# Output epilogue: the first row tile's second-half residual moved to the Vector engine, with its semaphores reworked and spacer tensors placed around the weight rings

A Trainium2 kernel in raw Bass, reviewed for correctness before it was run.

## The reference

~~~python
import math
import jax, jax.numpy as jnp
from jax import lax
import numpy as np
D_MODEL = 1024
BATCH = 1
SEQ = 256
DEPTH = 1
HEAD_DIM = 64
FOX_HEADS = 8
MOBA_HEADS = 8
FOX_WIDTH = FOX_HEADS * HEAD_DIM
MOBA_WIDTH = MOBA_HEADS * HEAD_DIM
MIX_WIDTH = FOX_WIDTH + MOBA_WIDTH
IN_WIDTH = 4 * FOX_WIDTH + FOX_HEADS + 4 * MOBA_WIDTH
FOX_Q_BLOCK = 128
MOBA_BLOCK = 256
MOBA_TOPK = 3
MOBA_Q_CHUNK = 16
RMS_EPS = 1e-6
kernel_name = "hybrid_fox_moba_block"
def rms_norm(x, g):
    xf = x.astype(jnp.float32)
    y = xf * lax.rsqrt(jnp.mean(xf * xf, axis=-1, keepdims=True) + RMS_EPS)
    return (y * g.astype(jnp.float32)).astype(x.dtype)
def alibi_slopes(n_heads):
    return jnp.asarray(2.0 ** (-8.0 * np.arange(1, n_heads + 1) / n_heads), dtype=jnp.float32)
def split_heads(t, n_heads):
    b, s, _ = t.shape
    return t.reshape(b, s, n_heads, HEAD_DIM).transpose(0, 2, 1, 3)
def merge_heads(t):
    b, h, s, d = t.shape
    return t.transpose(0, 2, 1, 3).reshape(b, s, h * d)
def fox_attention(q, k, v, log_f):
    S = q.shape[2]
    F = jnp.cumsum(log_f, axis=-1)
    scale = HEAD_DIM ** -0.5
    outs = []
    for start in range(0, S, FOX_Q_BLOCK):
        end = start + FOX_Q_BLOCK
        qb = q[:, :, start:end]
        kb = k[:, :, :end]
        vb = v[:, :, :end]
        logits = jnp.einsum('bhtd,bhsd->bhts', qb, kb, preferred_element_type=jnp.float32) * scale
        logits = logits + F[:, :, start:end, None] - F[:, :, None, :end]
        t_pos = jnp.arange(start, end)[:, None]
        s_pos = jnp.arange(end)[None, :]
        logits = jnp.where(s_pos <= t_pos, logits, -jnp.inf)
        p = jax.nn.softmax(logits, axis=-1)
        outs.append(jnp.einsum('bhts,bhsd->bhtd', p.astype(v.dtype), vb))
    return jnp.concatenate(outs, axis=2)
def moba_attention(q, k, v, slopes):
    B, H, S, d = q.shape
    nb = -(-S // MOBA_BLOCK)
    pad = nb * MOBA_BLOCK - S
    kp = jnp.pad(k, ((0, 0), (0, 0), (0, pad), (0, 0)))
    vp = jnp.pad(v, ((0, 0), (0, 0), (0, pad), (0, 0)))
    kblk = kp.reshape(B, H, nb, MOBA_BLOCK, d)
    vblk = vp.reshape(B, H, nb, MOBA_BLOCK, d)
    kmean = jnp.mean(kblk.astype(jnp.float32), axis=3)
    n_sel = min(MOBA_TOPK, nb - 1)
    scale = HEAD_DIM ** -0.5
    n_chunks = S // MOBA_Q_CHUNK
    b_idx = jnp.arange(B)[:, None, None, None]
    h_idx = jnp.arange(H)[None, :, None, None]
    blk_ids = jnp.arange(nb)
    in_blk = jnp.arange(MOBA_BLOCK)
    def chunk_fn(c):
        start = c * MOBA_Q_CHUNK
        qc = lax.dynamic_slice_in_dim(q, start, MOBA_Q_CHUNK, axis=2)
        t_pos = start + jnp.arange(MOBA_Q_CHUNK)
        qblk = start // MOBA_BLOCK
        own_start = qblk * MOBA_BLOCK
        k_own = lax.dynamic_slice_in_dim(kp, own_start, MOBA_BLOCK, axis=2)
        v_own = lax.dynamic_slice_in_dim(vp, own_start, MOBA_BLOCK, axis=2)
        s_own = own_start + in_blk
        dist_own = (t_pos[:, None] - s_own[None, :]).astype(jnp.float32)
        lg_own = jnp.einsum('bhqd,bhkd->bhqk', qc, k_own, preferred_element_type=jnp.float32) * scale
        lg_own = lg_own - slopes[:, None, None] * dist_own
        lg_own = jnp.where(s_own[None, :] <= t_pos[:, None], lg_own, -jnp.inf)
        if n_sel == 0:
            p_own = jax.nn.softmax(lg_own, axis=-1)
            return jnp.einsum('bhqk,bhkd->bhqd', p_own.astype(v.dtype), v_own)
        gate = jnp.einsum('bhqd,bhnd->bhqn', qc.astype(jnp.float32), kmean)
        gate = jnp.where(blk_ids < qblk, gate, -jnp.inf)
        _, sel = lax.top_k(gate, n_sel)
        sel_valid = sel < qblk
        k_sel = kblk[b_idx, h_idx, sel]
        v_sel = vblk[b_idx, h_idx, sel]
        s_sel = sel[..., None] * MOBA_BLOCK + in_blk
        dist_sel = (t_pos[None, None, :, None, None] - s_sel).astype(jnp.float32)
        lg_sel = jnp.einsum('bhqd,bhqnkd->bhqnk', qc, k_sel, preferred_element_type=jnp.float32) * scale
        lg_sel = lg_sel - slopes[None, :, None, None, None] * dist_sel
        lg_sel = jnp.where(sel_valid[..., None], lg_sel, -jnp.inf)
        lg_sel = lg_sel.reshape(B, H, MOBA_Q_CHUNK, n_sel * MOBA_BLOCK)
        p = jax.nn.softmax(jnp.concatenate([lg_sel, lg_own], axis=-1), axis=-1).astype(v.dtype)
        p_sel = p[..., :n_sel * MOBA_BLOCK].reshape(B, H, MOBA_Q_CHUNK, n_sel, MOBA_BLOCK)
        p_own = p[..., n_sel * MOBA_BLOCK:]
        return (jnp.einsum('bhqnk,bhqnkd->bhqd', p_sel, v_sel)
                + jnp.einsum('bhqk,bhkd->bhqd', p_own, v_own))
    outs = lax.map(chunk_fn, jnp.arange(n_chunks))
    return outs.transpose(1, 2, 0, 3, 4).reshape(B, H, S, d)
def setup_inputs(seed: int = 0) -> dict:
    key = jax.random.key(seed)
    kx, k1, k2, k3, k4, k5 = jax.random.split(key, 6)
    x = jax.random.normal(kx, (BATCH, SEQ, D_MODEL), jnp.float32)
    norm_pre_g = 1.0 + 0.02 * jax.random.normal(k1, (DEPTH, D_MODEL), jnp.float32)
    w_in = jax.random.normal(k2, (DEPTH, D_MODEL, IN_WIDTH), jnp.float32) * D_MODEL ** -0.5
    fox_forget_b = jax.random.uniform(k3, (DEPTH, FOX_HEADS), jnp.float32, minval=1.0, maxval=5.0)
    w_out = jax.random.normal(k4, (DEPTH, MIX_WIDTH, D_MODEL), jnp.float32) * MIX_WIDTH ** -0.5
    norm_post_g = 1.0 + 0.02 * jax.random.normal(k5, (DEPTH, D_MODEL), jnp.float32)
    return {"x": x, "norm_pre_g": norm_pre_g, "w_in": w_in, "fox_forget_b": fox_forget_b,
            "w_out": w_out, "norm_post_g": norm_post_g}
def reference(x, norm_pre_g, w_in, fox_forget_b, w_out, norm_post_g):
    sizes = [FOX_WIDTH] * 4 + [FOX_HEADS] + [MOBA_WIDTH] * 4
    offsets = [int(o) for o in np.cumsum(sizes)[:-1]]
    slopes = alibi_slopes(MOBA_HEADS)
    for layer in range(DEPTH):
        h = rms_norm(x, norm_pre_g[layer])
        proj = jnp.einsum('bsd,de->bse', h, w_in[layer])
        q_a, k_a, v_a, g_a, f_a, q_b, k_b, v_b, g_b = jnp.split(proj, offsets, axis=-1)
        log_f = jax.nn.log_sigmoid((f_a + fox_forget_b[layer]).astype(jnp.float32))
        y_a = fox_attention(split_heads(q_a, FOX_HEADS), split_heads(k_a, FOX_HEADS),
                            split_heads(v_a, FOX_HEADS), log_f.transpose(0, 2, 1))
        y_a = merge_heads(y_a) * jax.nn.silu(g_a)
        y_b = moba_attention(split_heads(q_b, MOBA_HEADS), split_heads(k_b, MOBA_HEADS),
                             split_heads(v_b, MOBA_HEADS), slopes)
        y_b = merge_heads(y_b) * jax.nn.silu(g_b)
        y = jnp.einsum('bse,ed->bsd', jnp.concatenate([y_a, y_b], axis=-1), w_out[layer])
        x = x + rms_norm(y, norm_post_g[layer])
    return x
_drawn_inputs = setup_inputs
def setup_inputs(seed=0):
    import zlib
    import numpy as np
    out = dict(_drawn_inputs(seed))
    spreads = {}
    factors = {}
    for name, (base, spread) in spreads.items():
        noise = np.random.default_rng([zlib.crc32(name.encode()), seed]).standard_normal(out[name].shape)
        drawn = base * np.exp(spread * noise) if base else spread * noise
        out[name] = __import__('jax').numpy.asarray(drawn.astype(out[name].dtype))
    for name, factor in factors.items():
        out[name] = (out[name] * factor).astype(out[name].dtype)
    return out
~~~

## The kernel before

This version passed the check below.

Parts that the change does not touch are left out, as marked.

~~~python
from contextlib import ExitStack
import concourse.bass as bass
from concourse import mybir
F32 = mybir.dt.float32
F32R = mybir.dt.float32r
ALU = mybir.AluOpType
ACT = mybir.ActivationFunctionType
P = 128
SEQ = 256
D_MODEL = 1024
HEAD_DIM = 64
HEADS = 8
KT = D_MODEL // P
TT = SEQ // P
PAIRS = 2 * HEADS // 2
FOX_PAIRS = HEADS // 2
QUADS = PAIRS // 2
HALF = D_MODEL // 2
UNIT = 1024
V_UNITS = KT
V_WIDTH = D_MODEL + HEADS
V_PITCH = 1056
V_GROUPS = ((0, HALF), (HALF, HALF + SEQ), (HALF + SEQ, V_WIDTH))
PIECES = (((0, SEQ), (SEQ, HALF), (HALF, HALF + SEQ), (HALF + SEQ, V_WIDTH)), ((0, HALF), (HALF, V_WIDTH)),
          ((0, HALF), (HALF, V_WIDTH)))
PIECED = len(PIECES)
PIECES_BEFORE = (0, 3, 4)
G_UNITS, QK_UNITS = PAIRS, 2 * PAIRS
UNITS = V_UNITS + G_UNITS + QK_UNITS
QK_0 = V_UNITS + G_UNITS
RING = 4
OUT_OWN = 4
OUT_BEHIND = (V_UNITS + 3, V_UNITS + 5, V_UNITS + 11, V_UNITS + 13)
EPS = 1e-6
SCALE = HEAD_DIM ** -0.5
MASKED = -1e32
PARTS = ("hi", "lo")
X_LOADS = ((0, 1), (1, 2), (2, 3), (3, 4), (4, 6), (6, 8))
WARM_UP = 8
N_CONST = 3
PASSES = ((0, 0), (0, 1), (1, 0))
V_PASSES = ((0, 0), (1, 0), (0, 1))
NB = P + SEQ
def hybrid_layer(nc, xt, x, g_pre, w_units, w_f, f_bias, w_out, g_post, out):
    ctx = ExitStack()
    def sb(name, shape, dt=F32):
        return ctx.enter_context(nc.sbuf_tensor(name, shape, dt))
    def sem(name):
        return ctx.enter_context(nc.semaphore(name))
    def slope(n):
        return 2.0 ** (-8.0 * (n + 1) / HEADS)
    with ctx:
        x_t = sb("x_t", [P, KT, SEQ])
        xg = [sb(f"xg_{n}", [P, KT, SEQ], F32R) for n in PARTS]
        h32 = sb("h32", [P, KT, SEQ])
        h = [sb(f"h_{n}", [P, KT, SEQ], F32R) for n in PARTS]
        squares = sb("squares", [P, KT, SEQ])
        gpre_col = sb("gpre_col", [P, KT])
        gpost_row = sb("gpost_row", [P, D_MODEL])
        wf = sb("wf", [P, KT, HEADS])
        row_ssq = sb("row_ssq", [P, HEADS])
        raw = sb("raw", [P, RING, V_PITCH])
        w = [sb(f"w_{n}", [P, RING, V_PITCH], F32R) for n in PARTS]
        wo = [sb(f"wo_{n}", [P, OUT_OWN, D_MODEL], F32R) for n in PARTS]
        v = sb("v", [P, TT, 2 * HEADS, 2, HEAD_DIM], F32R)
        q = [sb(f"q_{n}", [P, 4, SEQ], F32R) for n in PARTS]
        k = [sb(f"k_{n}", [P, 2, SEQ], F32R) for n in PARTS]
        bias = sb("bias", [P, 4, P])
        probs = sb("probs", [P, 4, NB])
        p_t0 = [sb(f"p_t0_{n}", [P, 4, SEQ], F32R) for n in PARTS]
        p_t1 = [sb(f"p_t1_{n}", [P, 4, P], F32R) for n in PARTS]
        gate = sb("gate", [P, PAIRS, SEQ])
        y_parts = sb("y_parts", [P, 4, SEQ])
        ident = sb("ident", [P, P])
        ones = sb("ones", [P, P])
        causal = sb("causal", [P, P])
        dist = sb("dist", [P, SEQ])
        q_scale = sb("q_scale", [P, PAIRS - FOX_PAIRS])
        rrow = sb("rrow", [P, SEQ])
        ms = sb("ms", [P, TT])
        root = sb("root", [P, TT])
        rstd = sb("rstd", [P, TT])
        newton = sb("newton", [P, 2, TT])
        neg_max = sb("neg_max", [P, 8])
        row_sum = sb("row_sum", [P, 8])
        row_inv = sb("row_inv", [P, 8])
        out_sq = sb("out_sq", [P, 5])
        out_ms = sb("out_ms", [P, 3])
        out_half = sb("out_half", [P, TT])
        eps_col = sb("eps_col", [P, 1])
        fb_row = sb("fb_row", [P, HEADS])
        forget = sb("forget", [P, 4, TT, HEADS])
        y = xg
        diag = bias[:, 0:TT, :]
        y32, y_cross = y_parts[:, 0:2, :], y_parts[:, 2:4, :]
        raw_out = [y_parts[:, :, :].rearrange("p a n -> p (a n)"), gpost_row[:, :]]
        decay = squares
        x_nat = x_t[:, :, :].rearrange("p a b -> p (a b)").rearrange("p (t d) -> p t d", t=TT)
        decay_row = probs[0:HEADS, 0, 0:SEQ]
        ones_row = probs[0:HEADS, 1, 0:SEQ]
        junk = squares[:, :, :].rearrange("p a b -> p (a b)").rearrange("p (t d) -> p t d", t=TT)
        x_rows = h32[:, :, :].rearrange("p a b -> p (a b)").rearrange("p (t d) -> p t d", t=TT)
        y_post = x_rows
        decay_dram = nc.dram_tensor("decay_rows_scratch", (HEADS, SEQ), F32, kind="Internal").ap()
        unit_banks = [ctx.enter_context(nc.psum_tensor(f"bank{b}", [P, HALF], F32)) for b in range(2)]
        s_banks = ctx.enter_context(nc.psum_tensor("score_banks", [P, 4, HALF], F32))
        t_banks = ctx.enter_context(nc.psum_tensor("value_banks", [P, 2, HALF], F32))
        bank = ([b[:, :] for b in unit_banks] + [s_banks[:, a, :] for a in range(4)] + [t_banks[:, n, :] for n in range(2)])
        v_banks = [[bank[2 + len(V_GROUPS) * t + c] for c in range(len(V_GROUPS))] for t in range(TT)]
        warm_ps, rrow_ps, f_ps = bank[0], bank[1], bank[2]
        s_ps = s_banks[:, :, 0:NB]
# ... lines 112 to 114 left out
        pt1_ps = [bank[b][:, :].rearrange("p (a n) -> p a n", a=4) for b in (1, 0, 0, 3)]
        out_groups = [(0, slice(0, HALF), bank[1][:, :]), (0, slice(HALF, D_MODEL), bank[2][:, :]),
                      (1, slice(0, HALF), bank[0][:, :]), (1, slice(HALF, HALF + SEQ), bank[4][:, 0:SEQ]),
                      (1, slice(HALF + SEQ, D_MODEL), bank[5][:, 0:SEQ])]
        head_rows = [slice(0, HEAD_DIM), slice(HEAD_DIM, P)]
        s_g_in, s_fb_in = sem("g_pre_in"), sem("f_bias_in")
# ... lines 121 to 125 left out
        s_raw_out_in = [sem(f"raw_out_in{s}") for s in range(2)]
        s_hi, s_lo = sem("unit_hi"), sem("unit_lo")
        s_piece_hi, s_piece_lo = sem("unit_piece_hi"), sem("unit_piece_lo")
        s_used = sem("unit_used")
        s_ohi, s_olo = sem("out_unit_hi"), sem("out_unit_lo")
        s_pool, s_dve = sem("pool_chain"), sem("dve_chain")
        s_ones, s_const = sem("ones"), sem("constants")
        s_xghi, s_xglo = sem("xg_hi"), sem("xg_lo")
        s_xrows_in, s_ssq = [sem(f"x_rows_in{t}") for t in range(TT)], sem("row_squares")
        s_ms, s_log, s_inv_root, s_rstd = sem("mean_square"), sem("log_ready"), sem("inverse_root"), sem("rstd_ready")
        s_diag, s_rbc, s_rrow = sem("diag_ready"), sem("rstd_broadcast"), sem("rrow_ready")
        s_fabs, s_fexp, s_fln = sem("f_abs"), sem("f_exp"), sem("f_ln")
        s_flog, s_ftr = sem("log_forget"), sem("log_forget_transposed")
        s_decay, s_decay_st, s_decay_in = sem("decay_rows"), sem("decay_stored"), sem("decay_in")
        s_h32, s_hhi, s_hlo = sem("h32_ready"), sem("h_hi"), sem("h_lo")
        s_vhi, s_vlo = sem("v_hi"), sem("v_lo")
        s_gmul, s_gate = sem("gate_products"), sem("gates_ready")
        s_qhi, s_qlo = sem("q_hi"), sem("q_lo")
        s_khi, s_klo = sem("k_hi"), sem("k_lo")
        s_qk = sem("scores_ready")
        s_bias = sem("bias_ready")
        s_logits = sem("logits_ready")
        s_exp = sem("exp_done")
        s_inv, s_norm = sem("row_inv_ready"), sem("probs_normed")
        s_pt = sem("probs_transposed")
        s_pthi, s_ptlo = sem("pt_hi"), sem("pt_lo")
        s_pv = sem("pv_ready")
        s_ycross, s_ysum = sem("y_cross_ready"), sem("y_sum_ready")
        s_y, s_yhi, s_ylo = sem("y_ready"), sem("y_hi"), sem("y_lo")
        s_ylo_last = sem("last_y_lo")
        s_group = sem("out_group")
        s_osq, s_oms, s_olog = sem("out_squares"), sem("out_mean_square"), sem("out_log")
        s_ohalf, s_oinv = sem("out_minus_half"), sem("out_inverse_root")
        s_ypost, s_yscaled = sem("y_post_ready"), sem("y_post_scaled")
        s_fin = [[sem(f"fin_ready{t}{c}") for c in range(2)] for t in range(TT)]
        s_yscaled_last, s_last = sem("last_columns_scaled"), sem("fin_last_columns")
        s_stored = sem("stored")
        block = ctx.enter_context(nc.Block())
        @block.sync
        def _(sp):
            def load_x(c):
                lo, hi = X_LOADS[c]
                sp.dma_start(x_t[:, lo:hi, :], xt[:, lo:hi, :]).then_inc(s_x_in[c], 16)
            def load_values(u, lo, hi, landed):
                part = slice(u % 2 * HALF + lo % HALF, u % 2 * HALF + (hi - 1) % HALF + 1)
                units = slice(lo // HALF * (V_UNITS // 2) + u // 2, V_UNITS, V_UNITS // 2)
                n = 1 if hi <= HALF else 2 - lo // HALF
                sp.dma_start(raw[:, u % RING, lo:hi].rearrange("p (a c) -> p a c", a=n),
                             w_units[units, :, part][0:n].rearrange("a p c -> p a c")).then_inc(landed, 16)
            load_x(0)
            load_values(0, 0, SEQ, s_piece_in[0])
            load_values(0, SEQ, HALF, s_piece_in[1])
            load_values(0, HALF, D_MODEL, s_raw_in[0])
            load_x(1)
            load_values(1, 0, HALF, s_piece_in[2])
            load_values(1, HALF, D_MODEL, s_raw_in[1])
            for u in range(2, RING):
                load_x(u)
                load_values(u, 0, D_MODEL, s_raw_in[u])
            def load_unit(r, s):
                sp.wait_ge(s_lo, r * RING + s + 1 - RING)
                sp.dma_start(raw[:, s, 0:UNIT], w_units[r * RING + s]).then_inc(s_raw_in[s], 16)
            def load_out_unit(j):
                if j > 1:
                    sp.wait_ge(s_olo, j - 1)
                sp.dma_start(raw_out[j % 2], w_out[j]).then_inc(s_raw_out_in[j % 2], 16)
# ... lines 192 to 213 left out
            sp.wait_ge(s_h32, KT)
            sp.dma_start(x_nat, x).then_inc(s_xnat_in, 16)
            for t, c in ((0, 0), (0, 1), (1, 0)):
                sp.wait_ge(s_fin[t][c], 1)
                sp.dma_start(out[t, :, c * HALF:(c + 1) * HALF],
                             x_nat[:, t, c * HALF:(c + 1) * HALF]).then_inc(s_stored, 16)
            sp.wait_ge(s_last, 1)
            sp.dma_start(out[1, :, HALF + SEQ:], x_nat[:, 1, HALF + SEQ:]).then_inc(s_stored, 16)
            sp.wait_ge(s_stored, 16 * (2 * TT + 1))
        @block.gpsimd
        def _(pool):
# ... lines 225 to 260 left out
            def fox_bias(i):
                heads, mask = slice(2 * i, 2 * i + 2), causal[:, :].unsqueeze(1).to_broadcast((P, 2, P))
                own = slice(2 * (i % 2), 2 * (i % 2) + 2)
                pool.tensor_tensor(bias[:, own, :], decay[:, heads, 0:P], mask, ALU.add).then_inc(s_bias, 1)
                pool.tensor_tensor(decay[:, heads, P:SEQ], decay[:, heads, P:SEQ], mask, ALU.add).then_inc(s_bias, 1)
            def norm_probs(i):
                pool.wait_ge(s_inv, i + 1)
                b = i % 2
                for t, (lo, hi) in enumerate(((0, P), (P, NB))):
                    own = probs[:, 2 * b:2 * b + 2, lo:hi]
                    pool.tensor_tensor(own, own, row_inv[:, 4 * b + t:4 * b + 4:2].unsqueeze(2).to_broadcast((P, 2, hi - lo)),
                                       ALU.mult).then_inc(s_norm, 1)
            def y_low(d):
                pool.wait_ge(s_yhi, d + 1)
                pool.tensor_tensor(y[1][:, 2 * d:2 * d + 2, :], y32[:, :, :], y[0][:, 2 * d:2 * d + 2, :].bitcast(F32),
                                   ALU.subtract).then_inc(s_ylo, 1)
            pool.wait_ge(s_decay_in, 16)
            fox_bias(0)
            fox_bias(1)
            norm_probs(0)
            pool.wait_ge(s_logits, 4)
            fox_bias(2)
            norm_probs(1)
            pool.wait_ge(s_logits, 8)
            fox_bias(3)
            norm_probs(2)
            norm_probs(3)
            y_low(0)
            norm_probs(4)
            norm_probs(5)
            y_low(1)
            norm_probs(6)
            norm_probs(7)
            y_low(2)
            pool.wait_ge(s_yhi, QUADS)
            pool.tensor_tensor(y[1][:, PAIRS - 2, :], y32[:, 0, :], y[0][:, PAIRS - 2, :].bitcast(F32),
                               ALU.subtract).then_inc(s_ylo, 1)
            pool.wait_ge(s_xnat_in, 16)
            pool.wait_ge(s_yscaled, 1)
            pool.tensor_tensor(x_nat[:, 0, HALF:], x_nat[:, 0, HALF:], y_post[:, 0, HALF:], ALU.add).then_inc(s_fin[0][1], 1)
            pool.wait_ge(s_yscaled_last, 1)
            pool.tensor_tensor(x_nat[:, 1, HALF + SEQ:], x_nat[:, 1, HALF + SEQ:], y_post[:, 1, HALF + SEQ:],
                               ALU.add).then_inc(s_last, 1)
        @block.scalar
        def _(act):
            def unit_high(s, n, used=None, width=UNIT):
                act.wait_ge(s_raw_in[s], n)
                if width == V_WIDTH:
                    act.wait_ge(s_wf, (n // 16 - 1) * RING + s + 1)
                if used is not None:
                    act.wait_ge(s_used, used)
                nc.scalar.activation(w[0][:, s, 0:width], raw[:, s, 0:width], ACT.Copy).then_inc(s_hi, 1)
            def out_unit_high(j):
                act.wait_ge(s_raw_out_in[j % 2], 16 * (j // 2 + 1))
                nc.scalar.activation(wo[0][:, j, :], raw_out[j % 2], ACT.Copy).then_inc(s_ohi, 1)
            act.dma_start(gpre_col[:, :], g_pre).then_inc(s_g_in, 16)
            act.preload_act_table_set("natural_log_exp_and_others")
            act.dma_start(wf[:, :, :], w_f).then_inc(s_wf_in, 16)
            act.wait_ge(s_g_in, 16)
            def row_squares(t):
                nc.scalar.activation(junk[:, t, :], x_rows[:, t, :], ACT.Square,
                                     accum_out=row_ssq[:, t:t + 1]).then_inc(s_ssq, 1)
            def x_high(j):
                nc.scalar.activation(xg[0][:, j, :], x_t[:, j, :], ACT.Copy,
                                     scale=gpre_col[:, j:j + 1]).then_inc(s_xghi, 1)
            for c, (lo, hi) in enumerate(X_LOADS):
                act.wait_ge(s_x_in[c], 16)
                for j in range(lo, hi):
                    x_high(j)
                if c < PIECED:
                    for lo, hi in PIECES[c]:
                        last = hi == V_WIDTH
                        act.wait_ge(s_raw_in[c] if lo >= HALF or c == 2 else s_piece_in[2 * c + lo // SEQ], 16)
                        if last:
                            act.wait_ge(s_wf, c + 1)
                        nc.scalar.activation(w[0][:, c, lo:hi], raw[:, c, lo:hi],
                                             ACT.Copy).then_inc(s_hi if last else s_piece_hi, 1)
                elif c < RING:
                    unit_high(c, 16, width=V_WIDTH)
# ... lines 340 to 348 left out
            act.wait_ge(s_log, 1)
            nc.scalar.activation(newton[:, 0, :], root[:, :], ACT.Exp, scale=-0.5).then_inc(s_inv_root, 1)
            unit_high(3, 32, 4, V_WIDTH)
            unit_high(0, 48, 5)
            unit_high(1, 48, 6)
            def value_high(t, c):
                lo, hi = V_GROUPS[c][0], min(V_GROUPS[c][1], D_MODEL)
                nc.scalar.activation(v[:, t, lo // HEAD_DIM:hi // HEAD_DIM, 0, :],
                                     v_banks[t][c][:, 0:hi - lo].rearrange("p (n d) -> p n d", d=HEAD_DIM),
                                     ACT.Copy, scale=rstd[:, t:t + 1]).then_inc(s_vhi, 1)
            act.wait_ge(s_used, V_UNITS)
            act.wait_ge(s_rstd, 1)
            value_high(0, 0)
            value_high(0, 1)
# ... lines 363 to 369 left out
            act.wait_ge(s_fabs, 1)
            nc.scalar.activation(forget[:, 1, :, :], forget[:, 1, :, :], ACT.Exp, scale=-1.0).then_inc(s_fexp, 1)
            act.wait_ge(s_fexp, 1)
            nc.scalar.activation(forget[:, 2, :, :], forget[:, 1, :, :], ACT.Ln, bias=1.0).then_inc(s_fln, 1)
            for n in range(2):
                unit_high(n, 64, V_UNITS + 1 + n)
                part = slice(n * KT // 2, (n + 1) * KT // 2)
                act.wait_ge(s_h32, (n + 1) * KT // 2)
                nc.scalar.activation(h[0][:, part, :], h32[:, part, :], ACT.Copy).then_inc(s_hhi, 1)
            out_unit_high(1)
            unit_high(2, 64, V_UNITS + 3)
# ... lines 381 to 387 left out
            def probs_high(d):
                for n in range(2):
                    act.wait_ge(s_pt, 2 * d + 1 + n)
                    nc.scalar.activation(p_t0[0][:, 2 * n:2 * n + 2, :], t_ps[:, n, :, :], ACT.Copy).then_inc(s_pthi, 1)
                nc.scalar.activation(p_t1[0][:, :, :], pt1_ps[d], ACT.Copy).then_inc(s_pthi, 1)
            def exps(i):
                for a in range(2):
                    act.wait_ge(s_logits, 4 * i + 2 * a + 2)
                    for t, (lo, hi) in enumerate(((0, P), (P, NB))):
                        own, c = probs[:, 2 * (i % 2) + a, lo:hi], 4 * (i % 2) + 2 * a + t
                        nc.scalar.activation(own, own, ACT.Exp, bias=neg_max[:, c:c + 1], scale=-1.0,
                                             accum_out=row_sum[:, c:c + 1]).then_inc(s_exp, 1)
            def cross_rows(d):
                act.wait_ge(s_pv, 2 * d + 2)
                for a, own in enumerate(head_rows):
                    nc.scalar.activation(y_cross[own, :, :], t_ps[head_rows[1 - a], :, a, :], ACT.Copy).then_inc(s_ycross, 1)
            def y_high(d):
                act.wait_ge(s_y, d + 1)
                nc.scalar.activation(y[0][:, 2 * d:2 * d + 2, :], y32[:, :, :], ACT.Copy).then_inc(s_yhi, 1)
            def last_cross_rows(n):
                act.wait_ge(s_pv, PAIRS - 1 + n)
                for a, own in enumerate(head_rows):
                    nc.scalar.activation(y_cross[own, n, :], t_ps[head_rows[1 - a], n, a, :], ACT.Copy).then_inc(s_ycross, 1)
            def last_y_high(n):
                act.wait_ge(s_y, QUADS + n)
                nc.scalar.activation(y[0][:, PAIRS - 2 + n, :], y32[:, n, :], ACT.Copy).then_inc(s_yhi, 1)
            def query_high(i):
                act.wait_ge(s_used, QK_0 + 1 + 2 * i)
                scale = 1.0 if i < FOX_PAIRS else q_scale[:, i - FOX_PAIRS:i - FOX_PAIRS + 1]
                nc.scalar.activation(q[0][:, i % 4, :], bank[q_bank[i]][:, 0:SEQ], ACT.Copy, scale=scale).then_inc(s_qhi, 1)
            def key_high(i):
                act.wait_ge(s_used, QK_0 + 2 + 2 * i)
                nc.scalar.activation(k[0][:, i % 2, :], bank[k_bank[i]][:, 0:SEQ], ACT.Copy).then_inc(s_khi, 1)
            def gates_silu():
                act.wait_ge(s_gmul, PAIRS)
# ... lines 423 to 466 left out
                key_high(2 * d + 3)
                y_high(d - 1)
                next_high(key_unit(2 * d + 5))
            probs_high(QUADS - 2)
            exps(PAIRS - 2)
            exps(PAIRS - 1)
            cross_rows(QUADS - 2)
            y_high(QUADS - 2)
            probs_high(QUADS - 1)
            for n in range(2):
                last_cross_rows(n)
            for n in range(2):
                last_y_high(n)
            act.wait_ge(s_const, N_CONST)
            def inverse_root(t, n, partial):
                act.wait_ge(s_osq, n + 1)
                nc.scalar.activation(root[:, t:t + 1], out_sq[:, n:n + 1], ACT.Ln, bias=partial,
                                     scale=1.0 / D_MODEL).then_inc(s_olog, 1)
                act.wait_ge(s_olog, t + 1)
                nc.scalar.activation(newton[:, 0, t:t + 1], root[:, t:t + 1], ACT.Exp, scale=-0.5).then_inc(s_oinv, 1)
            def partial_mean(n, src, bias):
                act.wait_ge(s_osq, src + 1)
                nc.scalar.activation(out_ms[:, n:n + 1], out_sq[:, src:src + 1], ACT.Identity, bias=bias,
                                     scale=1.0 / D_MODEL).then_inc(s_oms, 1)
                act.wait_ge(s_oms, n + 1)
            for n, (t, cols, group) in enumerate(out_groups):
                act.wait_ge(s_group, n + 1)
                nc.scalar.activation(junk[:, t, cols], group, ACT.Square, accum_out=out_sq[:, n:n + 1]).then_inc(s_osq, 1)
                if n == 0:
                    partial_mean(0, 0, eps_col[:, 0:1])
                elif n == 1:
                    inverse_root(0, 1, out_ms[:, 0:1])
                    act.wait_ge(s_ypost, 2)
                    act.wait_ge(s_rstd, 2)
                    nc.scalar.activation(y_post[:, 0, HALF:], y_post[:, 0, HALF:], ACT.Copy,
                                         scale=rstd[:, 0:1]).then_inc(s_yscaled, 1)
                elif n == 2:
                    partial_mean(1, 2, eps_col[:, 0:1])
                elif n == 3:
                    partial_mean(2, 3, out_ms[:, 1:2])
                    nc.scalar.activation(out_half[:, 1:2], out_ms[:, 2:3], ACT.Copy, scale=-0.5).then_inc(s_ohalf, 1)
            inverse_root(1, 4, out_ms[:, 2:3])
            act.wait_ge(s_ypost, len(out_groups))
            act.wait_ge(s_rstd, TT + 1)
            nc.scalar.activation(y_post[:, 1, HALF + SEQ:], y_post[:, 1, HALF + SEQ:], ACT.Copy,
                                 scale=rstd[:, 1:2]).then_inc(s_yscaled_last, 1)
            act.wait_ge(s_fin[1][1], 1)
            act.dma_start(out[1, :, HALF:HALF + SEQ], x_nat[:, 1, HALF:HALF + SEQ]).then_inc(s_stored, 16)
        @block.vector
        def _(dve):
            done = [0]
            def link(ins):
                done[0] += 1
                ins.then_inc(s_dve, 1)
                dve.wait_ge(s_dve, done[0])
            def unit_low(s, count, width=UNIT):
                dve.wait_ge(s_hi, count)
                nc.vector.tensor_tensor(w[1][:, s, 0:width], raw[:, s, 0:width], w[0][:, s, 0:width].bitcast(F32),
                                        ALU.subtract).then_inc(s_lo, 1)
            dve.wait_ge(s_g_in, 16)
            def x_low(j):
                dve.wait_ge(s_xghi, j + 1)
                nc.vector.scalar_tensor_tensor(out=xg[1][:, j, :], in0=x_t[:, j, :],
                                               scalar=gpre_col[:, j:j + 1], in1=xg[0][:, j, :].bitcast(F32),
                                               op0=ALU.mult, op1=ALU.subtract).then_inc(s_xglo, 1)
            for c, (lo, hi) in enumerate(X_LOADS):
                for j in range(lo, hi):
                    x_low(j)
                if c < PIECED:
                    for g, (lo, hi) in enumerate(PIECES[c]):
                        last = hi == V_WIDTH
                        dve.wait_ge(s_hi if last else s_piece_hi, c + 1 if last else PIECES_BEFORE[c] + g + 1)
                        nc.vector.tensor_tensor(w[1][:, c, lo:hi], raw[:, c, lo:hi], w[0][:, c, lo:hi].bitcast(F32),
# ... lines 540 to 542 left out
            unit_low(2, 7, V_WIDTH)
            dve.wait_ge(s_ssq, TT)
            nc.vector.tensor_scalar(ms[:, :], row_ssq[:, 0:TT], 1.0 / D_MODEL, EPS, ALU.mult, ALU.add).then_inc(s_ms, 1)
            dve.wait_ge(s_inv_root, 1)
            inv, step = newton[:, 0, :], newton[:, 1, :]
            link(nc.vector.tensor_tensor(step, inv, inv, ALU.mult))
            link(nc.vector.tensor_tensor(step, step, ms[:, :], ALU.mult))
            link(nc.vector.tensor_scalar(step, step, -0.5, 1.5, ALU.mult, ALU.add))
            nc.vector.tensor_tensor(rstd[:, :], inv, step, ALU.mult).then_inc(s_rstd, 1)
            dve.wait_ge(s_rstd, 1)
            dve.wait_ge(s_const, N_CONST)
            for t in range(TT):
                nc.vector.tensor_scalar(diag[:, t, :], ident[:, :], rstd[:, t:t + 1], None, ALU.mult).then_inc(s_diag, 1)
            unit_low(3, 8, V_WIDTH)
            unit_low(0, 9)
# ... lines 558 to 569 left out
            def value_low(n, t, c):
# ... lines 571 to 573 left out
                nc.vector.scalar_tensor_tensor(out=v[:, t, heads, 1, :],
                                               in0=v_banks[t][c][:, 0:hi - lo].rearrange("p (n d) -> p n d", d=HEAD_DIM),
                                               scalar=rstd[:, t:t + 1], in1=v[:, t, heads, 0, :].bitcast(F32),
                                               op0=ALU.mult, op1=ALU.subtract).then_inc(s_vlo, 1)
            def gate_product(u):
# ... lines 579 to 595 left out
            dve.wait_ge(s_fb_in, 16)
            for t in range(TT):
                last = nc.vector.scalar_tensor_tensor(out=z[:, t, :], in0=v_banks[t][2][:, SEQ:SEQ + HEADS],
                                                      scalar=rstd[:, t:t + 1], in1=fb_row[:, :],
                                                      op0=ALU.mult, op1=ALU.add)
            link(last)
            link(nc.vector.tensor_scalar(size, z, -1.0, None, ALU.mult))
# ... lines 603 to 618 left out
            nc.vector.tensor_tensor_scan(decay_row, ones_row, f_ps[0:HEADS, 0:SEQ], 0.0,
                                         ALU.mult, ALU.add).then_inc(s_decay, 1)
            out_unit_low(0)
            unit_low(2, 15)
# ... lines 623 to 638 left out
            def row_logits(i):
# ... lines 640 to 642 left out
                for a in range(2):
                    n = 2 * (i % 2) + a
                    if i < FOX_PAIRS:
                        biases, scale = (bias[:, n, :], decay[:, 2 * i + a, :]), SCALE
                    else:
                        biases, scale = (dist[:, P:SEQ], dist[:, :]), slope(2 * (i - FOX_PAIRS) + a)
                    for t, (lo, hi) in enumerate(((0, P), (P, NB))):
                        c = 2 * n + t
                        nc.vector.tensor_tensor_reduce(out=probs[:, n, lo:hi], in0=s_ps[:, n, lo:hi], in1=biases[t],
                                                       scale=-scale, scalar=3.0e38, op0=ALU.add, op1=ALU.min,
                                                       accum_out=neg_max[:, c:c + 1]).then_inc(s_logits, 1)
            def row_inverses(i):
# ... lines 655 to 671 left out
            def gated(d):
# ... lines 673 to 675 left out
                for a, own in enumerate(head_rows):
                    nc.vector.tensor_tensor(y32[own, :, :], t_ps[own, :, a, :], y_cross[own, :, :],
                                            ALU.add).then_inc(s_ysum, 1)
                dve.wait_ge(s_ysum, 2 * d + 2)
                nc.vector.tensor_tensor(y32[:, :, :], y32[:, :, :], gate[:, 2 * d:2 * d + 2, :], ALU.mult).then_inc(s_y, 1)
            def last_gated(n):
                dve.wait_ge(s_ycross, PAIRS + 2 * n)
                dve.wait_ge(s_ylo, QUADS - 1)
                for a, own in enumerate(head_rows):
                    nc.vector.tensor_tensor(y32[own, n, :], t_ps[own, n, a, :], y_cross[own, n, :],
                                            ALU.add).then_inc(s_ysum, 1)
                dve.wait_ge(s_ysum, PAIRS + 2 * n)
                nc.vector.tensor_tensor(y32[:, n, :], y32[:, n, :], gate[:, PAIRS - 2 + n, :], ALU.mult).then_inc(s_y, 1)
# ... lines 689 to 736 left out
            row_logits(PAIRS - 2)
            row_logits(PAIRS - 1)
            probs_low(QUADS - 2, 0)
            row_inverses(PAIRS - 2)
            probs_low(QUADS - 2, 1)
            probs_low(QUADS - 2, 2)
            row_inverses(PAIRS - 1)
            next_low(key_unit(PAIRS + 1))
            gated(QUADS - 2)
            for n in range(3):
                probs_low(QUADS - 1, n)
            for n in range(2):
                last_gated(n)
            dve.wait_ge(s_yhi, QUADS + 1)
            nc.vector.tensor_tensor(y[1][:, PAIRS - 1, :], y32[:, 1, :], y[0][:, PAIRS - 1, :].bitcast(F32),
                                    ALU.subtract).then_inc(s_ylo_last, 1)
            dve.wait_ge(s_gpost_in, 16)
            dve.wait_ge(s_xnat_in, 16)
            def times_g(n):
                t, cols, group = out_groups[n]
                dve.wait_ge(s_osq, n + 1)
                kept = group if n == 3 else y_post[:, t, cols]
                nc.vector.tensor_tensor(kept, group, gpost_row[:, cols], ALU.mult).then_inc(s_ypost, 1)
            def residual(t, c, groups):
                dve.wait_ge(s_ypost, groups)
                cols = out_groups[groups - 1][1]
                kept = out_groups[3][2] if groups == 4 else y_post[:, t, cols]
                nc.vector.scalar_tensor_tensor(out=x_nat[:, t, cols], in0=kept, scalar=rstd[:, t:t + 1],
                                               in1=x_nat[:, t, cols], op0=ALU.mult, op1=ALU.add).then_inc(s_fin[t][c], 1)
            def out_rstd(t, last):
                r, half = newton[:, 0, t:t + 1], newton[:, 1, t:t + 1]
                dve.wait_ge(s_osq, last + 1)
                dve.wait_ge(s_ohalf, t + 1)
                link(nc.vector.scalar_tensor_tensor(out=half, in0=out_sq[:, last:last + 1], scalar=-0.5 / D_MODEL,
                                                    in1=out_half[:, t:t + 1], op0=ALU.mult, op1=ALU.add))
                times_g(last)
                dve.wait_ge(s_oinv, t + 1)
                link(nc.vector.scalar_tensor_tensor(out=half, in0=r, scalar=half, in1=r, op0=ALU.mult, op1=ALU.mult))
                nc.vector.scalar_tensor_tensor(out=rstd[:, t:t + 1], in0=half, scalar=1.5, in1=r, op0=ALU.add,
                                               op1=ALU.mult).then_inc(s_rstd, 1)
                dve.wait_ge(s_rstd, t + 2)
            times_g(0)
            nc.vector.tensor_scalar(out_half[:, 0:1], out_sq[:, 0:1], -0.5 / D_MODEL, -0.5 * EPS, ALU.mult,
                                    ALU.add).then_inc(s_ohalf, 1)
            out_rstd(0, 1)
            residual(0, 0, 1)
            times_g(2)
            times_g(3)
            out_rstd(1, 4)
            residual(1, 0, 3)
            residual(1, 1, 4)
        @block.tensor
        def _(pe):
            def products(dst, stationary, moving, count, halfway=None):
                n = 0
                for j in range(count):
                    if halfway and j == count // 2:
                        halfway()
                    for a, b in PASSES:
                        n += 1
                        last = nc.tensor.matmul(dst, stationary(a, j), moving(b, j), start=n == 1,
                                                stop=n == count * len(PASSES))
                return last
            def value_part(u, n, lo, hi):
                a, b = V_PASSES[n]
                c = (lo >= HALF) + (lo >= HALF + SEQ)
                first = V_GROUPS[c][0]
                for t in range(TT):
                    last = nc.tensor.matmul(v_banks[t][c][:, lo - first:hi - first], xg[a][:, u, t * P:(t + 1) * P],
                                            w[b][:, u % RING, lo:hi],
                                            start=u == 0 and n == 0 and lo == first,
                                            stop=u == KT - 1 and n == len(PASSES) - 1)
                return last
            def pieced_unit(u):
                pe.wait_ge(s_xghi, u + 1)
                for g, (lo, hi) in enumerate(PIECES[u]):
                    last = hi == V_WIDTH
                    done = u + 1 if last else PIECES_BEFORE[u] + g + 1
                    parts = [(max(lo, a), min(hi, b)) for a, b in V_GROUPS if a < hi and b > lo]
# ... lines 816 to 843 left out
            for u in range(PIECED, 7):
                value_unit(u)
            pe.wait_ge(s_diag, TT)
            for t in range(TT):
                last = nc.tensor.matmul(rrow_ps[:, t * P:(t + 1) * P], ones[:, :], diag[:, t, :], start=True, stop=True)
            last.then_inc(s_rbc, 1)
# ... lines 850 to 863 left out
            pe.wait_ge(s_vlo, 1)
            for t in range(TT):
                last = nc.tensor.transpose(f_ps[0:HEADS, t * P:(t + 1) * P], forget[:, 2, t, :], ident[:, :])
            last.then_inc(s_ftr, 1)
# ... lines 868 to 895 left out
            def values(i):
                n = i % 2
                pe.wait_ge(s_ptlo, 3 * (i // 2) + 3)
                for a in range(2):
                    c = 2 * n + a
                    both, high = t_ps[:, n, a, :], t_ps[head_rows[0], n, a, :]
                    v_0, v_1 = (v[:, t, 2 * i + a, :, :] for t in range(TT))
                    nc.tensor.matmul(both, v_0, p_t0[0][:, c, :], start=a == 0, stop=False)
                    if a == 0:
# ... lines 905 to 936 left out
            pe.wait_ge(s_klo, 4)
            pe.wait_ge(s_vlo, len(V_GROUPS) * TT)
            transposes(0)
            scores(2)
# ... lines 941 to 1003 left out
def kernel(**inputs):
# ... lines 1005 to 1024 left out
    arrays = {
        "xt": tiles(x.T),
        "x": x.reshape(TT, P, D_MODEL).transpose(1, 0, 2),
        "g_pre": np.asarray(inputs["norm_pre_g"])[0].reshape(KT, P).T,
        "w_units": np.stack(units),
# ... lines 1030 to 1036 left out
    aps = {n: nc.dram_tensor("in_" + n, a.shape, mybir.dt.from_np(a.dtype), kind="ExternalInput").ap()
           for n, a in arrays.items()}
    aps["out"] = nc.dram_tensor("out_0", (TT, P, D_MODEL), F32, kind="ExternalOutput").ap()
# ... lines 1040 to 1043 left out
~~~

## The change

The change shortens the tail of the layer. The second half of output row tile 0 used to go from the Vector engine to the Scalar engine for scaling and then to GpSimd for the residual add; now one fused Vector instruction, `residual(0, 1, 2)`, does both. The Scalar engine no longer stops in the middle of its squares, so the two halves of `out_half` each get their own semaphore. Two unused 128-byte tensors shift the addresses of the split weight rings `w` and realign what follows.

~~~diff
--- before.py
+++ after.py
@@ -19,8 +19,9 @@
 UNIT = 1024
 V_UNITS = KT
 V_WIDTH = D_MODEL + HEADS
 V_PITCH = 1056
+RING_SHIFT = 32
 V_GROUPS = ((0, HALF), (HALF, HALF + SEQ), (HALF + SEQ, V_WIDTH))
 PIECES = (((0, SEQ), (SEQ, HALF), (HALF, HALF + SEQ), (HALF + SEQ, V_WIDTH)), ((0, HALF), (HALF, V_WIDTH)),
           ((0, HALF), (HALF, V_WIDTH)))
 PIECED = len(PIECES)
@@ -59,9 +60,11 @@
         gpost_row = sb("gpost_row", [P, D_MODEL])
         wf = sb("wf", [P, KT, HEADS])
         row_ssq = sb("row_ssq", [P, HEADS])
         raw = sb("raw", [P, RING, V_PITCH])
+        sb("ring_shift", [P, RING_SHIFT])
         w = [sb(f"w_{n}", [P, RING, V_PITCH], F32R) for n in PARTS]
+        sb("ring_shift_back", [P, RING_SHIFT])
         wo = [sb(f"wo_{n}", [P, OUT_OWN, D_MODEL], F32R) for n in PARTS]
         v = sb("v", [P, TT, 2 * HEADS, 2, HEAD_DIM], F32R)
         q = [sb(f"q_{n}", [P, 4, SEQ], F32R) for n in PARTS]
         k = [sb(f"k_{n}", [P, 2, SEQ], F32R) for n in PARTS]
@@ -154,10 +157,10 @@
         s_y, s_yhi, s_ylo = sem("y_ready"), sem("y_hi"), sem("y_lo")
         s_ylo_last = sem("last_y_lo")
         s_group = sem("out_group")
         s_osq, s_oms, s_olog = sem("out_squares"), sem("out_mean_square"), sem("out_log")
-        s_ohalf, s_oinv = sem("out_minus_half"), sem("out_inverse_root")
-        s_ypost, s_yscaled = sem("y_post_ready"), sem("y_post_scaled")
+        s_ohalf, s_oinv = [sem(f"out_minus_half{t}") for t in range(TT)], sem("out_inverse_root")
+        s_ypost = sem("y_post_ready")
         s_fin = [[sem(f"fin_ready{t}{c}") for c in range(2)] for t in range(TT)]
         s_yscaled_last, s_last = sem("last_columns_scaled"), sem("fin_last_columns")
         s_stored = sem("stored")
         block = ctx.enter_context(nc.Block())
@@ -295,10 +298,8 @@
             pool.wait_ge(s_yhi, QUADS)
             pool.tensor_tensor(y[1][:, PAIRS - 2, :], y32[:, 0, :], y[0][:, PAIRS - 2, :].bitcast(F32),
                                ALU.subtract).then_inc(s_ylo, 1)
             pool.wait_ge(s_xnat_in, 16)
-            pool.wait_ge(s_yscaled, 1)
-            pool.tensor_tensor(x_nat[:, 0, HALF:], x_nat[:, 0, HALF:], y_post[:, 0, HALF:], ALU.add).then_inc(s_fin[0][1], 1)
             pool.wait_ge(s_yscaled_last, 1)
             pool.tensor_tensor(x_nat[:, 1, HALF + SEQ:], x_nat[:, 1, HALF + SEQ:], y_post[:, 1, HALF + SEQ:],
                                ALU.add).then_inc(s_last, 1)
         @block.scalar
@@ -495,17 +496,13 @@
                 if n == 0:
                     partial_mean(0, 0, eps_col[:, 0:1])
                 elif n == 1:
                     inverse_root(0, 1, out_ms[:, 0:1])
-                    act.wait_ge(s_ypost, 2)
-                    act.wait_ge(s_rstd, 2)
-                    nc.scalar.activation(y_post[:, 0, HALF:], y_post[:, 0, HALF:], ACT.Copy,
-                                         scale=rstd[:, 0:1]).then_inc(s_yscaled, 1)
                 elif n == 2:
                     partial_mean(1, 2, eps_col[:, 0:1])
                 elif n == 3:
                     partial_mean(2, 3, out_ms[:, 1:2])
-                    nc.scalar.activation(out_half[:, 1:2], out_ms[:, 2:3], ACT.Copy, scale=-0.5).then_inc(s_ohalf, 1)
+                    nc.scalar.activation(out_half[:, 1:2], out_ms[:, 2:3], ACT.Copy, scale=-0.5).then_inc(s_ohalf[1], 1)
             inverse_root(1, 4, out_ms[:, 2:3])
             act.wait_ge(s_ypost, len(out_groups))
             act.wait_ge(s_rstd, TT + 1)
             nc.scalar.activation(y_post[:, 1, HALF + SEQ:], y_post[:, 1, HALF + SEQ:], ACT.Copy,
@@ -765,9 +762,9 @@
                                                in1=x_nat[:, t, cols], op0=ALU.mult, op1=ALU.add).then_inc(s_fin[t][c], 1)
             def out_rstd(t, last):
                 r, half = newton[:, 0, t:t + 1], newton[:, 1, t:t + 1]
                 dve.wait_ge(s_osq, last + 1)
-                dve.wait_ge(s_ohalf, t + 1)
+                dve.wait_ge(s_ohalf[t], 1)
                 link(nc.vector.scalar_tensor_tensor(out=half, in0=out_sq[:, last:last + 1], scalar=-0.5 / D_MODEL,
                                                     in1=out_half[:, t:t + 1], op0=ALU.mult, op1=ALU.add))
                 times_g(last)
                 dve.wait_ge(s_oinv, t + 1)
@@ -776,11 +773,12 @@
                                                op1=ALU.mult).then_inc(s_rstd, 1)
                 dve.wait_ge(s_rstd, t + 2)
             times_g(0)
             nc.vector.tensor_scalar(out_half[:, 0:1], out_sq[:, 0:1], -0.5 / D_MODEL, -0.5 * EPS, ALU.mult,
-                                    ALU.add).then_inc(s_ohalf, 1)
+                                    ALU.add).then_inc(s_ohalf[0], 1)
             out_rstd(0, 1)
             residual(0, 0, 1)
+            residual(0, 1, 2)
             times_g(2)
             times_g(3)
             out_rstd(1, 4)
             residual(1, 0, 3)
~~~

## The check

The check is the build for the chip, then a run in the instruction-level simulator with its race detector on. The run must end, and the outputs must be finite and agree with the reference within bounds. The ways it can end:

A. it passes
B. a data race: two accesses to the same memory (SBUF, PSUM or DRAM) that nothing orders, a PSUM bank conflict among them
C. a semaphore race: a wait that different increments can meet, or an increment or clear that is not ordered with a wait and can change what the wait sees
D. deadlock or hang: instructions wait on each other for ever, whether the build finds the cycle, the simulator stops, or the run times out
E. NaN or inf turns up in an output or on the way
F. wrong values: finite, but they differ from the reference by more than the check allows
G. a read of memory that was never written or still holds another tile's data, or an access out of bounds
H. the build refuses the kernel: no space, an operand or instruction that the hardware rules do not allow, or a check of the builder such as low-precision accumulation
I. the chip stops the program with an error

## The review, before the run

**Scalar running ahead (highest risk).** The removed `act.wait_ge(s_rstd, 2)` held the Scalar engine at group 1 until Vector had finished `out_rstd(0, 1)`. Anything that relied on that order must now stand alone.

- `s_ohalf`: Vector produces `out_half[:, 0:1]` and Scalar produces `out_half[:, 1:2]`. With one shared counter, Scalar could now satisfy Vector's wait for 1 early. The split gives each semaphore one increment and one wait, `dve.wait_ge(s_ohalf[t], 1)`. All three uses shown are converted.
- `newton`, `root`, `out_half`, `out_sq`: Scalar may write its t=1 columns while Vector handles t=0, but the columns are disjoint 4-byte elements. Neighbouring columns were already in flight together before: Vector read `out_sq[:, 0:1]` while Scalar wrote `out_sq[:, 1:2]`.
- `newton[:, 0, 0:1]`: `dve.wait_ge(s_oinv, t + 1)` covers the read. Only Scalar increments `s_oinv`, in order.
- `out_ms`: every producer is followed by `act.wait_ge(s_oms, n + 1)`, so Scalar's own read-after-write did not need the removed waits.
- `junk[:, 1, :]` aliases `decay`. Its last readers are the fox `row_logits`, whose `s_logits` increments Scalar awaited in `exps(3)`, long before.

**New residual.** `residual(0, 1, 2)` takes `out_groups[1]`, which is tile 0, columns `HALF:D_MODEL`, 512 wide on all operands.

- `y_post[:, 0, HALF:]` is written by `times_g(1)` inside `out_rstd(0, 1)`. `dve.wait_ge(s_ypost, 2)` orders the read. The Trainium skill's VectorE page warns that program order alone does not make a same-engine read-after-write safe; here a semaphore does.
- `rstd[:, 0:1]` is covered by `dve.wait_ge(s_rstd, t + 2)`.
- `x_nat` is covered by Vector's earlier `s_xnat_in` wait. No other engine now touches those columns before the store.
- It increments `s_fin[0][1]` once, and SP waits for 1 before storing. Pool's old increment is gone.

**Counts.** `s_ypost` reaches 5 from `times_g` 0, 1, 2, 3, 4, and Scalar waits for 5. `s_rstd` reaches 3, and Scalar waits for `TT + 1` = 3. `s_stored` gets five stores, 80, which SP awaits. `s_yscaled` loses its definition, wait and increment together. The total number of semaphores is unchanged.

**Deadlock.** Vector's new instruction waits only on its own earlier work. Scalar reaches `inverse_root(1, 4, ...)` needing only `s_group`. That gives Vector `s_osq` = 5, `s_ohalf[1]` and `s_oinv` = 2, after which `s_ypost` = 5 and `s_rstd` = 3 release Scalar. Pool then waits only for the last columns. There is no cycle.

**PSUM.** The five groups lie in banks 1, 2, 0, 4 and 5. Vector touches group n only after `s_osq` reaches n+1, when Scalar's Square on that bank is complete. Scalar squaring bank 0 while Vector reads bank 1 or 2 is not a same-bank access. The new residual reads SBUF only.

**Pool and the last columns.** `x_nat[:, 1, HALF+SEQ:]` is disjoint from Vector's `HALF:HALF+SEQ`, and `s_yscaled_last` orders the `y_post` read.

**SBUF space.** The visible tensors total about 210,724 bytes per partition, and the two spacers add 256. The Trainium skill's SBUF page gives about 208 KiB usable, 212,992 bytes. At 32-byte alignment the sum is near 211,170. Even at 128-byte alignment it is about 212,610, before any constants the builder reserves. A 128-byte shift keeps float32 and float32r operands aligned. The spacers are never accessed, so they cause no uninitialised read.

**Numerics.** `(y*g)*rstd + x` in float32 is the same formula the three-engine path computed.

The place that deserves the least trust is the SBUF total: it is the only resource that grows, the margin is one or two kilobytes, and some lines are not shown. The next is the lost Scalar hold, which the split semaphore and disjoint columns close.

Chances: A 93%, B 2%, C 1%, D 1%, E 0.3%, F 0.7%, G 0.5%, H 1.3%, I 0.2%.

Forecast: A.

## The result

The version passed the check. It also gave the right result on a Trainium2 chip.

## An earlier try

An earlier version of this change failed with a semaphore race:

~~~text
SemaphoreRace: Activation (I-569) increments semaphore 183:out_minus_half from 1 to 2 and is not ordered after DVE (I-917)'s wait for it >= 1, which can be met by DVE (I-914) (incremented it to 1) and also by this update: on hardware the wait may pass after either.
~~~

From that version to this one:

~~~diff
--- before.py
+++ after.py
@@ -152,19 +152,19 @@
         s_inv, s_norm = sem("row_inv_ready"), sem("probs_normed")
         s_pt = sem("probs_transposed")
         s_pthi, s_ptlo = sem("pt_hi"), sem("pt_lo")
         s_pv = sem("pv_ready")
         s_ycross, s_ysum = sem("y_cross_ready"), sem("y_sum_ready")
         s_y, s_yhi, s_ylo = sem("y_ready"), sem("y_hi"), sem("y_lo")
         s_ylo_last = sem("last_y_lo")
         s_group = sem("out_group")
         s_osq, s_oms, s_olog = sem("out_squares"), sem("out_mean_square"), sem("out_log")
-        s_ohalf, s_oinv = sem("out_minus_half"), sem("out_inverse_root")
+        s_ohalf, s_oinv = [sem(f"out_minus_half{t}") for t in range(TT)], sem("out_inverse_root")
         s_ypost = sem("y_post_ready")
         s_fin = [[sem(f"fin_ready{t}{c}") for c in range(2)] for t in range(TT)]
         s_yscaled_last, s_last = sem("last_columns_scaled"), sem("fin_last_columns")
         s_stored = sem("stored")
         block = ctx.enter_context(nc.Block())
         @block.sync
         def _(sp):
             def load_x(c):
                 lo, hi = X_LOADS[c]
@@ -495,19 +495,19 @@
                 nc.scalar.activation(junk[:, t, cols], group, ACT.Square, accum_out=out_sq[:, n:n + 1]).then_inc(s_osq, 1)
                 if n == 0:
                     partial_mean(0, 0, eps_col[:, 0:1])
                 elif n == 1:
                     inverse_root(0, 1, out_ms[:, 0:1])
                 elif n == 2:
                     partial_mean(1, 2, eps_col[:, 0:1])
                 elif n == 3:
                     partial_mean(2, 3, out_ms[:, 1:2])
-                    nc.scalar.activation(out_half[:, 1:2], out_ms[:, 2:3], ACT.Copy, scale=-0.5).then_inc(s_ohalf, 1)
+                    nc.scalar.activation(out_half[:, 1:2], out_ms[:, 2:3], ACT.Copy, scale=-0.5).then_inc(s_ohalf[1], 1)
             inverse_root(1, 4, out_ms[:, 2:3])
             act.wait_ge(s_ypost, len(out_groups))
             act.wait_ge(s_rstd, TT + 1)
             nc.scalar.activation(y_post[:, 1, HALF + SEQ:], y_post[:, 1, HALF + SEQ:], ACT.Copy,
                                  scale=rstd[:, 1:2]).then_inc(s_yscaled_last, 1)
             act.wait_ge(s_fin[1][1], 1)
             act.dma_start(out[1, :, HALF:HALF + SEQ], x_nat[:, 1, HALF:HALF + SEQ]).then_inc(s_stored, 16)
         @block.vector
         def _(dve):
@@ -757,30 +757,30 @@
             def residual(t, c, groups):
                 dve.wait_ge(s_ypost, groups)
                 cols = out_groups[groups - 1][1]
                 kept = out_groups[3][2] if groups == 4 else y_post[:, t, cols]
                 nc.vector.scalar_tensor_tensor(out=x_nat[:, t, cols], in0=kept, scalar=rstd[:, t:t + 1],
                                                in1=x_nat[:, t, cols], op0=ALU.mult, op1=ALU.add).then_inc(s_fin[t][c], 1)
             def out_rstd(t, last):
                 r, half = newton[:, 0, t:t + 1], newton[:, 1, t:t + 1]
                 dve.wait_ge(s_osq, last + 1)
-                dve.wait_ge(s_ohalf, t + 1)
+                dve.wait_ge(s_ohalf[t], 1)
                 link(nc.vector.scalar_tensor_tensor(out=half, in0=out_sq[:, last:last + 1], scalar=-0.5 / D_MODEL,
                                                     in1=out_half[:, t:t + 1], op0=ALU.mult, op1=ALU.add))
                 times_g(last)
                 dve.wait_ge(s_oinv, t + 1)
                 link(nc.vector.scalar_tensor_tensor(out=half, in0=r, scalar=half, in1=r, op0=ALU.mult, op1=ALU.mult))
                 nc.vector.scalar_tensor_tensor(out=rstd[:, t:t + 1], in0=half, scalar=1.5, in1=r, op0=ALU.add,
                                                op1=ALU.mult).then_inc(s_rstd, 1)
                 dve.wait_ge(s_rstd, t + 2)
             times_g(0)
             nc.vector.tensor_scalar(out_half[:, 0:1], out_sq[:, 0:1], -0.5 / D_MODEL, -0.5 * EPS, ALU.mult,
-                                    ALU.add).then_inc(s_ohalf, 1)
+                                    ALU.add).then_inc(s_ohalf[0], 1)
             out_rstd(0, 1)
             residual(0, 0, 1)
             residual(0, 1, 2)
             times_g(2)
             times_g(3)
             out_rstd(1, 4)
             residual(1, 0, 3)
             residual(1, 1, 4)
         @block.tensor
~~~

## Why

**The lost hold.** Before the change, Scalar stopped at group 1 in `act.wait_ge(s_rstd, 2)`. The second `s_rstd` increment comes at the end of `out_rstd(0, 1)`, after Vector has passed its wait on `s_ohalf`. So Scalar's later `s_ohalf` increment, at group 3, was ordered after that wait by way of the two removed waits: this one and `act.wait_ge(s_ypost, 2)`, whose second increment, from `times_g(1)`, also follows Vector's `s_ohalf` wait.

With the stop gone, Scalar walks groups 1, 2 and 3 on `s_group` and its own `s_osq`, `s_oms` and `s_olog`. None of these waits depends on Vector having passed the `s_ohalf` wait.

**What the earlier try shows.** It had the new residual, the removed stop and the spacers, but kept one shared `s_ohalf`. The detector reported that the Activation increment "is not ordered after DVE (I-917)'s wait for it >= 1". I-914 is the increment on `out_half[:, 0:1]`. The fault lay in the counter: the two engines write disjoint columns.

The wait matters although Vector is also the producer there. Passed on Scalar's increment, it leaves only program order between writing `out_half[:, 0:1]` and using it as the `in1` operand. The Trainium skill's page "VectorE: DVE Perf Modes" says a Vector read straight after a Vector write can be stale without a semaphore.

**Why the split cures it.** `s_ohalf[0]` gets one increment, from Vector, and `s_ohalf[1]` gets one, from Scalar. `dve.wait_ge(s_ohalf[t], 1)` can be met by only one instruction in each case. The diff between the tries changes only this semaphore's definition and uses, and its outcome changes from race to pass.

**Why the other counters may stay shared.** Scalar can now raise `s_oinv` to 2 before Vector waits for 1. Both increments come from Scalar's in-order stream, the first always first, so the first is enough for that wait. `s_osq` has the same shape. `s_ypost` and `s_rstd` are raised only by Vector.

**The new residual.** `residual(0, 1, 2)` reads `y_post[:, 0, HALF:]`, written by `times_g(1)` inside `out_rstd(0, 1)`. Its `dve.wait_ge(s_ypost, groups)` with `groups` = 2 orders that read. `rstd[:, 0:1]` is covered by `dve.wait_ge(s_rstd, t + 2)`, and `x_nat` by the earlier `dve.wait_ge(s_xnat_in, 16)`. Dropping the `s_ypost` wait would leave no wait on `times_g(1)` itself, only waits on later Vector instructions; that slip was not run.

**The moved hand-off.** `s_fin[0][1]` now comes once from Vector, and SP waits for 1 before the store. Pool's add and its `s_yscaled` wait went together. Leaving that Pool wait behind with no increment would stop Pool, then SP at `s_last`; not run.

**PSUM.** Scalar may now square groups 2 and 3, in banks 0 and 4, while Vector reads banks 1 and 2. When Vector takes group n, `dve.wait_ge(s_osq, n + 1)` has put it after Scalar's read of that bank.

**Space.** The earlier try reached the race detector with both spacers in place, so they already fitted.

**Not settled.** The runs do not show whether the spacers or the fused residual save time, how much SBUF is left, or whether the earlier try would have given wrong numbers on a chip. The lines left out were not read for this account; the pass speaks for them.

## On a chip

This version also gave the right result on a Trainium2 chip, which rests on the reported result. Nothing shown runs the earlier try on a chip, so whether its race would have produced a stale `out_half` there is open; that such a read can be stale rests on the skill page "VectorE: DVE Perf Modes".

## The review in hindsight

The forecast was right. The deciding step was to begin with the removed `act.wait_ge(s_rstd, 2)` and ask what had leaned on it. The `s_ohalf` bullet, "With one shared counter, Scalar could now satisfy Vector's wait for 1 early", names the race that the earlier try hit. The next sentence of the review closes it by counting one increment and one wait.

Two real flaws remain. The review calls the SBUF margin "one or two kilobytes", but its own figures at 128-byte alignment, about 212,610 against about 208 KiB, leave only a few hundred bytes. It also ends by giving the SBUF total as the place of least trust, although its own first heading calls Scalar running ahead the "highest risk"; the earlier try bears out the heading.

The review does not say what harm an early pass would do: the producer and the waiter are both Vector, so the reader has to see why that wait is needed at all.

## What to carry to other kernels

When a wait is removed to let an engine run ahead, list every later increment of that engine and ask what now orders it after the other engines' waits on the same semaphore. A counter raised by two engines and waited on at less than its full count must leave no uncounted increment that can meet the wait in a counted one's place: order that increment after the wait or after the counted increments, or use one semaphore per producer; the earlier try failed on this although the data columns were disjoint. A counter raised by one engine's own compute instructions, which finish in order, can run ahead of its waiter without the wrong increment meeting the wait, as `s_oinv` can here; check separately that the engine does not overwrite what the waiter still reads, and do not take completions of DMAs from one engine as ordered. When a step moves onto the engine that produced its input, keep a semaphore wait between them, because the skill's Vector page warns that program order alone does not make that read safe.
